# A change to a kernel

A Trainium2 kernel in Tile. Each change is traced through the code before it is run; then its result is given, and at the end why.

## The inputs

From the reference program:

~~~python
D_MODEL = 1024
BATCH = 1
SEQ = 512
DEPTH = 1
ROPE_THETA = 10000.0
NORM_EPS = 1e-6
GN_EPS = 1e-5
RET_HEADS = 4
RET_DK = 64
RET_DV = 128
RET_CHUNK = 128
NSA_HEADS = 8
NSA_KV_HEADS = 2
NSA_DK = 64
NSA_GROUP = NSA_HEADS // NSA_KV_HEADS
CMP_BLOCK = 32
CMP_STRIDE = 16
CMP_HID = 256
SLC_BLOCK = 64
SLC_TOPK = 16
SLC_LOCAL = 2
WINDOW = 512
NSA_QBLOCK = 128
SEL_BIG = 1e9
NEG = -1e30
D_RET = RET_HEADS * RET_DV
D_NSA = NSA_HEADS * NSA_DK
D_MIX = D_RET + D_NSA
RET_QK = RET_HEADS * RET_DK
NSA_KV = NSA_KV_HEADS * NSA_DK
NSA_GATES = 3 * NSA_HEADS
SPLITS = [RET_QK, RET_QK, D_RET, D_RET, D_NSA] + [NSA_KV] * 6 + [NSA_GATES]
IN_COLS = sum(SPLITS)
D_FF = 2816
CONV_WIDTH = 3
kernel_name = 'hybrid_retention_nsa_convffn_sandwich'
_drawn_inputs = setup_inputs
def setup_inputs(seed: int = 0) -> dict:
    key = jax.random.key(seed)
    ks = jax.random.split(key, 20)
    L = DEPTH
    def nrm(k, shape, scale):
        return jax.random.normal(k, shape, jnp.float32) * scale
    def gain(k, shape):
        return 1.0 + 0.02 * jax.random.normal(k, shape, jnp.float32)
    return {
        'x': nrm(ks[0], (BATCH, SEQ, D_MODEL), 1.0),
        'norm_mix_pre': gain(ks[1], (L, D_MODEL)),
        'w_in': nrm(ks[2], (L, D_MODEL, IN_COLS), D_MODEL ** -0.5),
        'ret_gn_w': gain(ks[3], (L, D_RET)),
        'cmp_k_pos': nrm(ks[4], (L, CMP_BLOCK, NSA_DK), 0.02),
        'cmp_k_w1': nrm(ks[5], (L, CMP_BLOCK * NSA_DK, CMP_HID), (CMP_BLOCK * NSA_DK) ** -0.5),
        'cmp_k_w2': nrm(ks[6], (L, CMP_HID, NSA_DK), CMP_HID ** -0.5),
        'cmp_v_pos': nrm(ks[7], (L, CMP_BLOCK, NSA_DK), 0.02),
        'cmp_v_w1': nrm(ks[8], (L, CMP_BLOCK * NSA_DK, CMP_HID), (CMP_BLOCK * NSA_DK) ** -0.5),
        'cmp_v_w2': nrm(ks[9], (L, CMP_HID, NSA_DK), CMP_HID ** -0.5),
        'w_out': nrm(ks[10], (L, D_MIX, D_MODEL), D_MIX ** -0.5),
        'norm_mix_post': gain(ks[11], (L, D_MODEL)),
        'norm_ffn_pre': gain(ks[12], (L, D_MODEL)),
        'ffn_w_up': nrm(ks[13], (L, D_MODEL, 2 * D_FF), D_MODEL ** -0.5),
        'ffn_conv': nrm(ks[14], (L, CONV_WIDTH, 2 * D_FF), CONV_WIDTH ** -0.5),
        'ffn_w_down': nrm(ks[15], (L, D_FF, D_MODEL), D_FF ** -0.5),
        'norm_ffn_post': gain(ks[16], (L, D_MODEL)),
    }
def setup_inputs(seed=0):
    import zlib
    import numpy as np
    out = dict(_drawn_inputs(seed))
    spreads = {}
    factors = {'ret_gn_w': 3.929,
     'cmp_k_pos': 64.0,
     'cmp_v_pos': 6.579,
     'norm_mix_post': 3.439,
     'norm_ffn_pre': 3.483,
     'norm_ffn_post': 17.482}
    for name, (base, spread) in spreads.items():
        noise = np.random.default_rng([zlib.crc32(name.encode()), seed]).standard_normal(out[name].shape)
        drawn = base * np.exp(spread * noise) if base else spread * noise
        out[name] = __import__('jax').numpy.asarray(drawn.astype(out[name].dtype))
    for name, factor in factors.items():
        out[name] = (out[name] * factor).astype(out[name].dtype)
    return out
~~~

## The kernel

This version passes the check below. Parts that the changes do not touch are left out, as marked.

~~~python
from contextlib import ExitStack
import numpy as np
import concourse.bacc as bacc
import concourse.bass as bass
import concourse.tile as tile
from concourse import mybir
F32 = mybir.dt.float32
F32R = mybir.dt.float32r
AF = mybir.ActivationFunctionType
ALU = mybir.AluOpType
AX = mybir.AxisListType
P = 128
D = 1024
S = 512
NT = 4
KT = 8
DFF = 2816
NF = DFF // P
NCMP = 31
NEG = -1e30
RH = 4
LOOKAHEAD = 2
TLS = False
SCALE = "ADAA"
ORDER = (0, 1, 2, 3)
QUANTA = (2, 3, 4, 5)
PRE = 6
def _rope_tables(pos, dim):
    inv = 1.0 / (10000.0 ** (np.arange(0, dim, 2, dtype=np.float32) / np.float32(dim)))
    ang = pos.astype(np.float32)[:, None] * inv.astype(np.float32)[None, :]
    c, s = np.cos(ang).astype(np.float32), np.sin(ang).astype(np.float32)
    return np.concatenate([c, c], 1), np.concatenate([-s, s], 1)
class _Pack:
    def __init__(self):
        self.parts, self.off, self.n = [], {}, 0
    def add(self, name, a):
        a = np.ascontiguousarray(a, dtype=np.float32).reshape(P, -1)
        self.off[name] = (self.n, a.shape[1])
        self.parts.append(a)
        self.n += a.shape[1]
    def array(self):
        return np.ascontiguousarray(np.concatenate(self.parts, 1))
def _constants():
    pk = _Pack()
    pk.add("ident", np.eye(P))
    c, s = _rope_tables(np.arange(S), 64)
    pk.add("C", c.reshape(NT, P, 64).transpose(1, 0, 2))
    pk.add("S", s.reshape(NT, P, 64).transpose(1, 0, 2))
    i = np.arange(P)
    tri = np.zeros((P, S))
# ... lines 51 to 64 left out
    cc, cs = _rope_tables(np.tile(end, 4), 64)
# ... lines 66 to 76 left out
    def kpack(m, n):
        k, c = m.shape
        return np.ascontiguousarray(m.reshape(k // (P * n), n, P, c).transpose(0, 2, 1, 3))
# ... lines 80 to 96 left out
    sm = _Pack()
# ... lines 98 to 107 left out
def _body(ctx, tc, io, out, soff, coff):
    nc = tc.nc
    cp = ctx.enter_context(tc.tile_pool(name="cp", bufs=1))
    st = ctx.enter_context(tc.tile_pool(name="st", bufs=4))
    gp = ctx.enter_context(tc.tile_pool(name="gp", bufs=1))
    pp = ctx.enter_context(tc.tile_pool(name="pp", bufs=1, space=bass.MemoryType.PSUM))
    act, dve, pool, sync = nc.scalar, nc.vector, nc.gpsimd, nc.sync
    class pe:
# ... lines 116 to 118 left out
        def note(i):
            if pe.anchor is not None:
                tc.add_manual_dep(i.ins, pe.anchor, mybir.DependencyInfo(
                    mybir.DependencyClass.NoSync, mybir.DependencyReason.DATA), reason="pace")
                pe.anchor = None
            pe.last = i.ins.name
            return i
        @staticmethod
        def matmul(*a, **k):
            return pe.note(nc.tensor.matmul(*a, **k))
        @staticmethod
        def transpose(*a, **k):
            return pe.note(nc.tensor.transpose(*a, **k))
    cnt = [0]
    def nm(s):
        cnt[0] += 1
        return f"{s}_{cnt[0]}"
    def s4(shape, dt=F32, n="s"):
        return gp.tile(shape, dt, name=nm(n), tag="s4", bufs=18)
    def k8(shape, dt=F32, n="k"):
        return gp.tile(shape, dt, name=nm(n), tag="k8", bufs=5)
    def s2(shape, dt=F32, n="t"):
        return gp.tile(shape, dt, name=nm(n), tag="s2", bufs=9)
    def pt(shape, n="P"):
        return gp.tile(shape, F32, name=nm(n), tag="P", bufs=8)
    def tiny(shape, n="y"):
        return gp.tile(shape, F32, name=nm(n), tag="tiny", bufs=16)
    def acc(n="acc"):
        return pp.tile([P, 512], F32, name=nm(n), tag="acc", bufs=4)
    def mps(n="m"):
        return pp.tile([P, 512], F32, name=nm(n), tag="m", bufs=3)
    def copy(o, i, scale=None):
        if scale is None:
            act.activation(o, i, AF.Copy)
        else:
            act.activation(o, i, AF.Copy, scale=scale)
    def f(ap):
        return ap.bitcast(F32)
    pieces = []
    for nme in ("w_rg", "w_k", "w_v"):
        pieces += [(io[nme][j], (2, io[nme].shape[3])) for j in range(4)]
    for j in range(4):
        pieces += [(io["w_nq"][j], (2, 512)), (io["w1k"][j], (4, 256)), (io["w1v"][j], (4, 256))]
    for nme in ("w_rqk", "w_rv", "wo0", "wo1"):
        pieces += [(io[nme][j], (2, 512)) for j in range(4)]
    pieces += [(io["wup"][i, gv], (KT, P)) for i in range(NF) for gv in range(2)]
    pieces += [(io["wdn"][k], (1, D)) for k in range(NF)]
    ready = []
    taken = [0]
    def lo_pool(i):
        return 24 <= i < 32
    def fetch():
        i = len(ready)
        if i >= len(pieces):
            return
        src, (a, b) = pieces[i]
        raw = st.tile([P, a, b], F32, name=nm("raw"), tag="raw", bufs=2)
        parts = [slice(q, q + 1) for q in range(a)] if i == 0 else [slice(0, a)]
        for q in parts:
            sync.dma_start(raw[:, q], src[:, q])
        wh = st.tile([P, a, b], F32R, name=nm("wh"), tag="wh", bufs=4)
        wl = st.tile([P, a, b], F32R, name=nm("wl"), tag="wl", bufs=4)
        eng = pool if lo_pool(i) else dve
        for q in parts:
            copy(wh[:, q], raw[:, q])
            eng.tensor_tensor(wl[:, q], raw[:, q], f(wh[:, q]), op=ALU.subtract)
        ready.append((wh, wl))
    def nextw():
        i = taken[0]
        taken[0] += 1
        while len(ready) < min(i + 1 + LOOKAHEAD, len(pieces)):
            fetch()
        return ready[i]
    sm = cp.tile([P, io["small"].shape[1]], F32, name="sm")
    act.dma_start(sm, io["small"])
    xh, xl = [], []
    nwo = soff["nw"][0]
    for j in range(4):
        raw = s4([P, 2, S], n="xraw")
        for a in range(2):
            sync.dma_start(raw[:, a, :], io["xT"][j, :, a, :])
        h, l = s4([P, 2, S], F32R, "xh"), s4([P, 2, S], F32R, "xl")
        for a in range(2):
            sc = sm[:, nwo + 2 * j + a:nwo + 2 * j + a + 1]
            copy(h[:, a, :], raw[:, a, :], scale=sc)
            dve.scalar_tensor_tensor(l[:, a, :], raw[:, a, :], sc, f(h[:, a, :]), op0=ALU.mult, op1=ALU.subtract)
        xh.append(h)
        xl.append(l)
        if len(ready) < 4:
            fetch()
    cn = cp.tile([P, io["consts"].shape[1]], F32, name="cn")
    sync.dma_start(cn, io["consts"])
    def C(name):
        o, n = coff[name]
        return cn[:, o:o + n]
    def M(name):
        o, n = soff[name]
        return sm[:, o:o + n]
    ident = C("ident")
    mhalf = cp.tile([P, 8], F32, name="mhalf")
    pool.memset(mhalf, -0.5)
    ropeC = C("C").rearrange("p (t d) -> p t d", t=NT)
    ropeS = C("S").rearrange("p (t d) -> p t d", t=NT)
    gnw = s2([P, 512], n="gnw")
    sync.dma_start(gnw, io["gnw"].to_broadcast([P, 512]))
    def rsqrt(o, var, n):
        pool.tensor_tensor(o, var, mhalf[:, :n], op=ALU.pow)
    ss = cp.tile([P, 4], F32, name="ss")
    rstd = cp.tile([P, 4], F32, name="rstd")
    nrstd = cp.tile([P, 4], F32, name="nrstd")
    ksr = cp.tile([P, 4, RH], F32, name="ksr")
    def input_norm():
        for t in range(NT):
            raw = s4([P, D], n="xnat")
            sync.dma_start(raw, io["x"][t * P:(t + 1) * P, :])
            act.activation(raw, raw, AF.Square, accum_out=ss[:, t:t + 1])
        dve.tensor_scalar(ss, ss, 1.0 / D, 1e-6, op0=ALU.mult, op1=ALU.add)
        rsqrt(rstd, ss, 4)
        dve.tensor_scalar(nrstd, rstd, -1.0, None, op0=ALU.mult)
        dve.tensor_tensor(ksr, rstd.unsqueeze(2).to_broadcast([P, 4, RH]),
                          C("ks").unsqueeze(1).to_broadcast([P, 4, RH]), op=ALU.mult)
    def mm3(o, ah, al, bh, bl, start, stop):
        pe.matmul(o, ah, bh, start=start, stop=False)
        pe.matmul(o, ah, bl, start=False, stop=False)
        pe.matmul(o, al, bh, start=False, stop=stop)
    def chunk(lh, ll, ncols, evac, fine=8):
        n = 0
        accs = [acc() for _ in range(NT)]
        for j in range(4):
            wh, wl = nextw()
            if j < 3:
                order = [(a, t) for a in range(2) for t in range(NT)]
            else:
                order = [(a, t) for t in range(NT) for a in range(2)]
            for a, t in order:
                ts = slice(t * P, (t + 1) * P)
                mm3(accs[t][:, :ncols], lh[j][:, a, ts], ll[j][:, a, ts], wh[:, a, :], wl[:, a, :],
                    j == 0 and a == 0, j == 3 and a == 1)
                n += 1
                if n % fine == 0 and n < 32:
                    yield
                if j == 3 and a == 1:
                    evac(t, accs[t])
        yield
    def rope(o, xr, nh, t, outdup=False, split=None, eng=dve):
        ct = ropeC[:, t, :].unsqueeze(1)
        st_ = ropeS[:, t, :].unsqueeze(1)
        a = s2([P, nh, 64], n="ra")
        b = s2([P, nh, 64], n="rb")
        eng.tensor_tensor(a, xr, ct.to_broadcast([P, nh, 64]), op=ALU.mult)
        eng.tensor_tensor(b[:, :, 0:32], xr[:, :, 32:64], st_[:, :, 0:32].to_broadcast([P, nh, 32]), op=ALU.mult)
# ... lines 270 to 273 left out
        elif split:
            for i, o in enumerate(split):
                eng.tensor_tensor(o.rearrange("p (h d) -> p h d", h=4), a[:, 4 * i:4 * i + 4, :],
                                  b[:, 4 * i:4 * i + 4, :], op=ALU.add)
        else:
            eng.tensor_tensor(o, a, b, op=ALU.add)
    def transpose4(src):
        m = mps("tp").rearrange("p (a b) -> p a b", a=4)
        for q in range(4):
            pe.transpose(m[:, q, :], src(q), ident)
        return m
    G = k8([P, NT, 512], n="G")
    def ev_rg(t, a):
        act.activation(G[:, t, :], a, AF.Silu, scale=rstd[:, t:t + 1])
        pool.tensor_tensor(G[:, t, :], G[:, t, :], gnw, op=ALU.mult)
    KH, KL = k8([P, 4, S], F32R, "KH"), k8([P, 4, S], F32R, "KL")
    TC = [k8([P, 16, 2, 2, 32], F32R, "Tc") for _ in range(2)]
    for kv in range(2):
        pool.memset(f(TC[kv][64:128, :, :, :, 31:32]), 0.0)
    pos = M("pos").rearrange("p (a j) -> p a j", a=2)
    def ev_k(t, a):
        ts = slice(t * P, (t + 1) * P)
        xr = s2([P, 4, 64], n="xr")
        copy(xr, a[:, 0:256].rearrange("p (h d) -> p h d", h=4), scale=rstd[:, t:t + 1])
        kcd = s2([P, 4, 2, 64], n="kcd")
        copy(kcd, a[:, 256:512].rearrange("p (h d) -> p h d", h=4).unsqueeze(2).to_broadcast([P, 4, 2, 64]),
             scale=rstd[:, t:t + 1])
        kd = s2([P, 4, 2, 64], n="kd")
        rope(kd, xr, 4, t, outdup=True)
        m = transpose4(lambda q: kd[:, q, :, :].rearrange("p a d -> p (a d)"))
        copy(KH[:, :, ts], m)
        dve.tensor_tensor(KL[:, :, ts], m, f(KH[:, :, ts]), op=ALU.subtract)
        m = transpose4(lambda q: kcd[:, q, :, :].rearrange("p a d -> p (a d)"))
        U = s2([P, 4, 8, 16], n="U")
        mv = m.rearrange("p (kv g) (n j) -> p kv (g n) j", kv=2, j=16)
# ... lines 309 to 311 left out
        for kv in range(2):
            for half in range(2):
# ... lines 314 to 316 left out
                n1 = 8 * t + 8 - half
                r = slice(64 * half, 64 * half + 64)
                src = U[r, 2 * kv:2 * kv + 2, u0:8, :]
                hi = TC[kv][r, :, 0, :, n0:n1].rearrange("p j g n -> p g n j")
                lo = TC[kv][r, :, 1, :, n0:n1].rearrange("p j g n -> p g n j")
                copy(hi, src)
                dve.tensor_tensor(lo, src, f(hi), op=ALU.subtract)
    VV = [s4([P, 2, 4, 2, 64], F32R, "VV") for _ in range(2)]
    gates = cp.tile([P, NT, 3, 8], F32, name="gates")
    def ev_v(t, a):
        av = a[:, 0:256].rearrange("p (h d) -> p h d", h=4)
        v = VV[t // 2][:, t % 2]
        copy(v[:, :, 0, :], av, scale=rstd[:, t:t + 1])
        dve.scalar_tensor_tensor(v[:, :, 1, :], av, rstd[:, t:t + 1], f(v[:, :, 0, :]), op0=ALU.mult, op1=ALU.subtract)
        g = gates[:, t].rearrange("p a b -> p (a b)")
        act.activation(g, a[:, 256:280], AF.Exp, scale=nrstd[:, t:t + 1])
        dve.tensor_scalar(g, g, 1.0, None, op0=ALU.add)
        dve.reciprocal(g, g)
    TQ = [s4([P, 4, 2, P], F32R, "TQ") for _ in range(NT)]
    def ev_nq(t, a):
        xr = s2([P, 8, 64], n="xr")
        copy(xr, a.rearrange("p (h d) -> p h d", h=8), scale=rstd[:, t:t + 1])
        qn = s2([P, 8, 64], n="qn")
        rope(qn, xr, 8, t)
        m = transpose4(lambda q: qn[:, 2 * q:2 * q + 2, :].rearrange("p a d -> p (a d)"))
        for e in range(2):
            r = slice(64 * e, 64 * e + 64)
            z = slice(64 - 64 * e, 128 - 64 * e)
            copy(TQ[t][r, :, e, :], m[r])
            dve.tensor_tensor(TQ[t][z, :, e, :], m[r], f(TQ[t][r, :, e, :]), op=ALU.subtract)
    KC = cp.tile([P, 2, 64], F32R, name="KC")
    VC = cp.tile([P, 2, 4, 2, 64], F32R, name="VC")
    pool.memset(f(VC), 0.0)
    cacc = []
    def compress_mm(kv, j4):
        if not cacc:
            cacc.extend([pp.tile([P, 512], F32, name=nm("cacc"), tag="pv", bufs=1), mps("cacc")])
        a = cacc[kv]
        wh, wl = nextw()
        for jj in range(4):
            j = 4 * j4 + jj
            lhs = TC[kv][:, j].rearrange("p a g n -> p (a g n)")
            pe.matmul(a[:, :256], lhs, wh[:, jj, :], start=j == 0, stop=False)
            pe.matmul(a[:, :256], lhs, wl[:, jj, :], start=False, stop=j == 15)
    def compress(kv):
# ... lines 362 to 389 left out
        else:
            hT = s2([P, 2, 2, 4, 32], n="hidT")
            for hc in range(2):
                src = m[:, hc * 64:hc * 64 + 64].rearrange("p (g n) -> p g n", g=2)
                dve.tensor_copy(hT[:, hc], src.unsqueeze(2).to_broadcast([P, 2, 4, 32]))
            o = mps("vc")
            for g in range(2):
                for hc in range(2):
# ... lines 398 to 400 left out
            for h in range(4):
                r = slice(32 * h, 32 * h + 32)
                copy(VC[r, :, h, 0, :], ov[r])
                dve.tensor_tensor(VC[r, :, h, 1, :], ov[r], f(VC[r, :, h, 0, :]), op=ALU.subtract)
    y32 = [s4([P, 2, S], n="y32") for _ in range(2)]
    cadd = C("cadd").rearrange("p (t n) -> p t n", t=NT)
    cmul = C("cmul").rearrange("p (t n) -> p t n", t=NT)
    mask = C("mask")
    class Unit:
        def __init__(self, g, qb):
            self.g, self.qb, self.N = g, qb, P * (qb + 1)
            self.qts = [TQ[qb][:, 2 * g + h // 2, h % 2, :] for h in range(4)]
            self.sums, self.rr, self.nmx = tiny([P, 12], "sums"), tiny([P, 12], "rr"), tiny([P, 8], "nmx")
            self.gt = gates[:, qb, :, 4 * g:4 * g + 4]
            self.Ps, self.pv = [None, None], None
        def gate(self, b):
            s = slice(4 * b, 4 * b + 4)
            r = self.rr[:, s]
            dve.tensor_scalar(r, self.sums[:, s], 1e-30, None, op0=ALU.max)
            dve.reciprocal(r, r)
            dve.tensor_tensor(r, r, self.gt[:, b, :], op=ALU.mult)
        def soft(self, b):
            N, Ps = self.N, []
            self.Ps[b] = Ps
            def score(h):
                m = mps("s")
                pe.matmul(m[:, :N], self.qts[h], KH[:, 2 * b + self.g, :N], start=True, stop=False)
                pe.matmul(m[:, :N], self.qts[h], KL[:, 2 * b + self.g, :N], start=False, stop=True)
                p_ = pt([P, N], n="P")
                c = 4 * b + h
                dve.tensor_tensor_reduce(p_, m[:, :N], mask[:, S - N:], scale=-0.125, scalar=3e38, op0=ALU.add,
                                         op1=ALU.min, accum_out=self.nmx[:, c:c + 1])
                act.activation(p_, p_, AF.Exp, bias=self.nmx[:, c:c + 1], scale=-1.0,
                               accum_out=self.sums[:, 4 + c:5 + c])
                Ps.append(p_)
                if h == 3:
                    self.gate(b + 1)
                    for i in range(4):
                        sc = self.rr[:, 4 * (b + 1) + i:4 * (b + 1) + i + 1]
                        if SCALE[i] == "A":
                            copy(Ps[i], Ps[i], scale=sc)
                        else:
                            dve.tensor_scalar(Ps[i], Ps[i], sc, None, op0=ALU.mult)
            return [lambda h=h: score(h) for h in range(4)]
        def out(self, b):
            if self.pv is None:
                self.pv = pp.tile([P, 512], F32, name=nm("pv"), tag="pv", bufs=1)
            Ps, parts = self.Ps[b], {}
            def trans(kb):
                m = transpose4(lambda h: Ps[h][:, kb * P:(kb + 1) * P])
                ph, pl = s2([P, 4, P], F32R, "ph"), s2([P, 4, P], F32R, "pl")
                copy(ph, m)
                dve.tensor_tensor(pl, m, f(ph), op=ALU.subtract)
                parts[kb] = ph, pl
            def pvmm(kb):
                ph, pl = parts[kb]
                v = VV[kb // 2][:, kb % 2, 2 * b + self.g].rearrange("p a d -> p (a d)")
                last = b == 1 and kb == self.qb
                pe.matmul(self.pv, v, ph.rearrange("p a b -> p (a b)"), start=b == 0 and kb == 0, stop=False)
                pe.matmul(self.pv, v, pl.rearrange("p a b -> p (a b)"), start=False, stop=last)
            seq = []
            for kb in range(self.qb + 1):
                seq.append(lambda kb=kb: trans(kb))
                if kb > 0:
                    seq.append(lambda kb=kb: pvmm(kb - 1))
            seq.append(lambda: pvmm(self.qb))
            return seq
        def csoft(self):
# ... lines 469 to 473 left out
            e = gp.tile([P, 4, 32], F32, name=nm("ce"), tag="ce", bufs=2)
# ... lines 475 to 484 left out
        def cout(self):
            m = mps("ct")
            pe.transpose(m[:, 0:P], self.e.rearrange("p h n -> p (h n)"), ident)
            ch = gp.tile([P, P], F32R, name=nm("ch"), tag="ch", bufs=2)
            cl = gp.tile([P, P], F32R, name=nm("cl"), tag="ch", bufs=2)
            copy(ch, m[:, 0:P])
            dve.tensor_tensor(cl, m[:, 0:P], f(ch), op=ALU.subtract)
            for h in range(4):
                vc = VC[:, self.g, h].rearrange("p a d -> p (a d)")
                for c in (ch, cl):
                    pe.matmul(self.pv[:, h * P:(h + 1) * P], vc, c, start=False, stop=False)
        def finish(self):
            g, ts = self.g, slice(self.qb * P, self.qb * P + P)
            lo = s2([64, 512], n="pvl")
            copy(lo, self.pv[64:128, :])
            for q in range(2):
                dve.tensor_tensor(y32[g][64 * q:64 * q + 64, :, ts],
                                  self.pv[0:64, 256 * q:256 * q + 256].rearrange("p (a b) -> p a b", a=2),
                                  lo[:, 256 * q:256 * q + 256].rearrange("p (a b) -> p a b", a=2), op=ALU.add)
    RN, RQ, RK, RV, rets, yns, rdefer = [], [], [], [], [], [], []
    def ret_alloc():
        RQ.append(s4([P, NT, 2, P], n="RQ"))
        RK.append(k8([P, NT, 2, 2, P], n="RK"))
        pool.memset(RK[0][0:64, :, :, 1, :], 0.0)
        pool.memset(RK[0][64:128, :, :, 0, :], 0.0)
        RV.append(k8([P, NT, 512], n="RV"))
        RN.append(s4([P, NT, 256], n="RN"))
    def ev_rqk(t, a):
        xr = s2([P, 8, 64], n="xr")
        copy(xr[:, 0:4, :], a[:, 0:256].rearrange("p (h d) -> p h d", h=4), scale=rstd[:, t:t + 1])
        dve.tensor_tensor(xr[:, 4:8, :], a[:, 256:512].rearrange("p (h d) -> p h d", h=4),
                          ksr[:, t, :].unsqueeze(2).to_broadcast([P, 4, 64]), op=ALU.mult)
        kn, qn = RN[0][:, t, :], s2([P, 256], n="rqn")
        rope(xr, xr, 8, t, split=(qn, kn), eng=pool)
        def later():
            m = transpose4(lambda q: (qn, kn)[q // 2][:, (q % 2) * P:(q % 2 + 1) * P])
            copy(RQ[0][:, t], m[:, 0:2, :])
            for q in range(2):
                r = slice(64 * q, 64 * q + 64)
                copy(RK[0][r, t, :, q, :], m[r, 2:4, :])
        rdefer.append(later)
    def ev_rv(t, a):
        copy(RV[0][:, t, :], a, scale=rstd[:, t:t + 1])
    yh, yl = [], []
    def y_alloc():
        for _ in range(4):
            yh.append(s4([P, 2, S], F32R, "yh"))
            yl.append(s4([P, 2, S], F32R, "yl"))
    ST = cp.tile([P, 2, 2, P], F32, name="ST")
    pool.memset(ST, 0.0)
    gC = C("gC")
    def ret_a(t):
        rq, rk, rv = RQ[0][:, t], RK[0][:, t], RV[0][:, t, :]
        m = mps("rs").rearrange("p (h i) -> p h i", h=4)
        for h in range(4):
            pe.matmul(m[:, h, :], rk[:, h // 2, h % 2, :], rq[:, h // 2, :], start=True, stop=True)
        yield
        sT = s2([P, 4, P], n="sT")
        dve.tensor_tensor(sT, m, C("rmask").unsqueeze(1).to_broadcast([P, 4, P]), op=ALU.mult)
        yield
        o = acc("ro").rearrange("p (h e) -> p h e", h=4)
        for h in range(4):
            pe.matmul(o[:, h, :], sT[:, h, :], rv[:, h * P:(h + 1) * P], start=True, stop=t == 0)
            if t > 0:
                pe.matmul(o[:, h, :], rq[:, h // 2, :], ST[:, h // 2, h % 2, :], start=False, stop=True)
        if t < 3:
            kvp = mps("kv").rearrange("p (a b e) -> p a b e", a=2, b=2)
            for p in range(2):
                pe.matmul(kvp[:, p].rearrange("p b e -> p (b e)"), RN[0][:, t, p * P:(p + 1) * P],
                          rv[:, 256 * p:256 * p + 256], start=True, stop=True)
            for q in range(2):
                r = slice(64 * q, 64 * q + 64)
                if t > 0:
                    dve.tensor_tensor(ST[r, :, q, :], kvp[r, :, q, :], ST[r, :, q, :], op=ALU.add)
                else:
                    dve.tensor_copy(ST[r, :, q, :], kvp[r, :, q, :])
            for p in range(2):
                dve.tensor_scalar(ST[:, p], ST[:, p], gC[:, p:p + 1], None, op0=ALU.mult)
        bs, mv = tiny([P, 4, 6], "bs"), tiny([P, 4, 2], "mv")
        for h in range(4):
            dve.bn_stats(bs[:, h, :], o[:, h, :])
            dve.bn_aggr(mv[:, h, :], bs[:, h, :])
        rs = tiny([P, 4], "rs")
        dve.tensor_tensor(rs, mv[:, :, 1], C("xi2"), op=ALU.mult)
        dve.tensor_scalar(rs, rs, 1e-5, None, op0=ALU.add)
        rsqrt(rs, rs, 4)
        pool.tensor_tensor(rs, rs, C("xi"), op=ALU.mult)
        gv = G[:, t, :].rearrange("p (h e) -> p h e", h=4)
        pool.tensor_tensor(gv, gv, rs.unsqueeze(2).to_broadcast([P, 4, P]), op=ALU.mult)
        rets.append((o, mv, gv))
    def ret_n(t):
        o, mv, gv = rets[t]
        yn = s2([P, 4, P], n="yn")
        yns.append(yn)
        for h in range(4):
            dve.scalar_tensor_tensor(yn[:, h, :], o[:, h, :], mv[:, h, 0:1], gv[:, h, :], op0=ALU.subtract,
                                     op1=ALU.mult)
    def ret_b(t):
        ts = slice(t * P, (t + 1) * P)
        m = transpose4(lambda q: yns[t][:, q, :])
        for p in range(2):
            copy(yh[p][:, :, ts], m[:, 2 * p:2 * p + 2, :])
            dve.tensor_tensor(yl[p][:, :, ts], m[:, 2 * p:2 * p + 2, :], f(yh[p][:, :, ts]), op=ALU.subtract)
    def y_nsa():
        for g in range(2):
            copy(yh[2 + g], y32[g])
            dve.tensor_tensor(yl[2 + g], y32[g], f(yh[2 + g]), op=ALU.subtract)
    def run(gen):
        for _ in gen:
            pass
    g0 = chunk(xh, xl, 512, ev_rg)
    next(g0)
    input_norm()
    run(g0)
    run(chunk(xh, xl, 512, ev_k))
    run(chunk(xh, xl, 280, ev_v))
    gn = chunk(xh, xl, 512, ev_nq)
    for j4 in range(4):
        next(gn)
        compress_mm(0, j4)
        compress_mm(1, j4)
    run(gn)
    ret_alloc()
    def filler():
        yield from chunk(xh, xl, 512, ev_rqk, fine=2)
        for i, _ in enumerate(chunk(xh, xl, 512, ev_rv, fine=2)):
            if rdefer and i % 2 == 1:
                rdefer.pop(0)()
            yield
        y_alloc()
        for i in range(NT + 2):
            if 0 <= i - 2:
                ret_b(i - 2)
            if 0 <= i - 1 < NT:
                ret_n(i - 1)
            if i < NT:
                yield from ret_a(i)
            yield
    fl = filler()
    def weave(seq, n):
        done = 0
        for i, op in enumerate(seq):
            op()
            mark = pe.last
            while done < n * (i + 1) // len(seq):
                pe.anchor = mark
                next(fl, None)
                pe.anchor = None
                done += 1
    def step(cur, prev):
        u, b = cur if cur else (None, 0)
        seq = list(u.soft(b)) if u else []
        if b == 1:
            seq.append(u.csoft)
        if prev is not None:
            w, c = prev
            o = w.out(c)
            if c == 1:
                o.insert(min(2, len(o) - 1), w.cout)
                o.append(w.finish)
            seq += o
        weave(seq, QUANTA[u.qb if u else 3])
    if True:
        for _ in range(PRE):
            next(fl)
        compress(0)
        compress(1)
        prev = None
        for qb in ORDER:
            for g in range(2):
                u = Unit(g, qb)
                for b in range(2):
                    step((u, b), prev)
                    prev = (u, b)
        step(None, prev)
        for _ in fl:
            pass
    y_nsa()
    wpost = s4([P, D], n="wpost")
    sync.dma_start(wpost, io["bcast"][0:1, :].to_broadcast([P, D]))
    wpre = s4([P, D], n="wpre")
    sync.dma_start(wpre, io["bcast"][1:2, :].to_broadcast([P, D]))
    mix = [s4([P, D], n="mix") for _ in range(NT)]
    sm2 = cp.tile([P, NT, 2], F32, name="sm2")
    junk = cp.tile([P, 512], mybir.dt.bfloat16, name="junk")
    def ev_wo0(t, a):
        act.activation(mix[t][:, 0:512], a, AF.Copy)
        act.activation(junk, a, AF.Square, accum_out=sm2[:, t, 0:1])
    run(chunk(yh, yl, 512, ev_wo0))
    w1p = [nextw() for _ in range(4)]
    h2h = [s4([P, 2, S], F32R, "h2h") for _ in range(4)]
    h2l = [s4([P, 2, S], F32R, "h2l") for _ in range(4)]
    x2 = []
    hns = [None] * NT
    def wo1(t):
        ts = slice(t * P, (t + 1) * P)
        a = acc("wo1")
        for j in range(4):
            for b in range(2):
                mm3(a, yh[j][:, b, ts], yl[j][:, b, ts], w1p[j][0][:, b, :], w1p[j][1][:, b, :],
                    j == 0 and b == 0, j == 3 and b == 1)
        act.activation(junk, a, AF.Square, accum_out=sm2[:, t, 1:2])
        r = tiny([P, 4], "r1")
        dve.tensor_tensor(r[:, 0:1], sm2[:, t, 0:1], sm2[:, t, 1:2], op=ALU.add)
        dve.tensor_scalar(r[:, 0:1], r[:, 0:1], 1.0 / D, 1e-6, op0=ALU.mult, op1=ALU.add)
        rsqrt(r[:, 1:2], r[:, 0:1], 1)
        xr = s4([P, D], n="xres")
        sync.dma_start(xr, io["x"][ts, :])
        x2.append(mix[t])
        m0, m1 = mix[t][:, 0:512], mix[t][:, 512:1024]
        dve.scalar_tensor_tensor(m0, m0, r[:, 1:2], wpost[:, 0:512], op0=ALU.mult, op1=ALU.mult)
        dve.scalar_tensor_tensor(m1, a, r[:, 1:2], wpost[:, 512:1024], op0=ALU.mult, op1=ALU.mult)
        dve.tensor_tensor(mix[t], mix[t], xr, op=ALU.add)
        act.activation(xr, mix[t], AF.Square, accum_out=r[:, 2:3])
# ... lines 699 to 702 left out
    def h2(t):
        ts = slice(t * P, (t + 1) * P)
        for q in range(2):
            m = transpose4(lambda k: hns[t][:, (4 * q + k) * P:(4 * q + k + 1) * P])
            for p in range(2):
                j = 2 * q + p
                copy(h2h[j][:, :, ts], m[:, 2 * p:2 * p + 2, :])
                dve.tensor_tensor(h2l[j][:, :, ts], m[:, 2 * p:2 * p + 2, :], f(h2h[j][:, :, ts]), op=ALU.subtract)
    cw = M("cw").rearrange("p (c w) -> p c w", w=3)
    acts = [k8([P, 4, S], n="act") for _ in range(5)]
    acts.append(s4([P, 2, S], n="act"))
    def up(a, w, c0, c1):
        wh, wl = w
        for k in range(KT):
            bh, bl = h2h[k // 2][:, k % 2, c0:c1], h2l[k // 2][:, k % 2, c0:c1]
            pe.matmul(a[:, c0:c1], wh[:, k, :], bh, start=k == 0, stop=False)
            pe.matmul(a[:, c0:c1], wh[:, k, :], bl, start=False, stop=False)
            pe.matmul(a[:, c0:c1], wl[:, k, :], bh, start=False, stop=k == KT - 1)
    def conv(a, i):
        v = s2([P, S], n="v")
        copy(v, a, scale=cw[:, i, 2:3])
        dve.scalar_tensor_tensor(v[:, 1:], a[:, :S - 1], cw[:, i, 1:2], v[:, 1:], op0=ALU.mult, op1=ALU.add)
        dve.scalar_tensor_tensor(v[:, 2:], a[:, :S - 2], cw[:, i, 0:1], v[:, 2:], op0=ALU.mult, op1=ALU.add)
        return v
    def glu(i, ag, av):
        g = conv(ag, i)
        act.activation(g, g, AF.Gelu_apprx_tanh)
        v = conv(av, NF + i)
        dve.tensor_tensor(acts[i // 4][:, i % 4, :], g, v, op=ALU.mult)
# ... lines 732 to 754 left out
    dacc += [[mps("d"), mps("d")], [mps("d"), pp.tile([P, 512], F32, name=nm("d"), tag="pv", bufs=1)]]
    TAIL = 4
    def split_act(k):
        src = acts[k // 4][:, k % 4, :]
        ah, al = s2([P, S], F32R, "ah"), s2([P, S], F32R, "al")
        copy(ah, src)
        dve.tensor_tensor(al, src, f(ah), op=ALU.subtract)
        return ah, al
    def down(t, k, A, W):
        ts = slice(t * P, (t + 1) * P)
        (ah, al), (wh, wl) = A, W
        for c in range(2):
            cs = slice(c * 512, c * 512 + 512)
            mm3(dacc[t][c], ah[:, ts], al[:, ts], wh[:, 0, cs], wl[:, 0, cs], k == 0, k == NF - 1)
    for k in range(NF - TAIL):
        W = nextw()
        A = split_act(k)
        for t in range(NT):
            down(t, k, A, W)
    tail = []
# ... lines 775 to 777 left out
        ts = slice(t * P, (t + 1) * P)
# ... lines 779 to 795 left out
def kernel(**inputs):
    from concourse.bass_utils import run_bass_kernel_spmd
    arrays, soff, coff = _layout(inputs)
    nc = bacc.Bacc("TRN2", target_bir_lowering=False, num_devices=1)
    io = {k: nc.dram_tensor(k, v.shape, F32, kind="ExternalInput").ap() for k, v in arrays.items()}
    out = nc.dram_tensor("out_0_dram", (S, D), F32, kind="ExternalOutput").ap()
    with tile.TileContext(nc, schedule_with_timeline_sim=TLS) as tc, ExitStack() as ctx:
        _body(ctx, tc, io, out, soff, coff)
    r = run_bass_kernel_spmd(nc, [arrays], core_ids=[0])
    return r.results[0]["out_0_dram"].reshape(1, S, D)
~~~

## The check

Each version is built for the chip and then run in the instruction-level simulator with its race detector on. The run must end, and the outputs must be finite and agree with the reference within bounds. A version can fail by a data race, a semaphore race, a deadlock, NaN or inf, wrong values, a read of memory that it has not written, or a refusal by the build. The simulator fills memory that was never written with NaN and refuses most reads of bytes that still belong to an earlier tile. Tile gives a tile its slot at its first write; tiles of one tag take their slots in the order in which the code first writes them, while other ready work may be reordered; a deadlock over slots is found when the kernel is built.

## Change 1, to the kernel above

~~~diff
--- before.py
+++ after.py
@@ -23,7 +23,7 @@
 TLS = False
 SCALE = "ADAA"
 ORDER = (0, 1, 2, 3)
-QUANTA = (2, 3, 4, 5)
+QUANTA = (3, 4, 5, 5)
 PRE = 6
 def _rope_tables(pos, dim):
     inv = 1.0 / (10000.0 ** (np.arange(0, dim, 2, dtype=np.float32) / np.float32(dim)))
@@ -138,9 +138,9 @@
     def k8(shape, dt=F32, n="k"):
         return gp.tile(shape, dt, name=nm(n), tag="k8", bufs=5)
     def s2(shape, dt=F32, n="t"):
-        return gp.tile(shape, dt, name=nm(n), tag="s2", bufs=9)
+        return gp.tile(shape, dt, name=nm(n), tag="s2", bufs=10)
     def pt(shape, n="P"):
-        return gp.tile(shape, F32, name=nm(n), tag="P", bufs=8)
+        return gp.tile(shape, F32, name=nm(n), tag="P", bufs=10)
     def tiny(shape, n="y"):
         return gp.tile(shape, F32, name=nm(n), tag="tiny", bufs=16)
     def acc(n="acc"):
@@ -155,12 +155,14 @@
     def f(ap):
         return ap.bitcast(F32)
     pieces = []
-    for nme in ("w_rg", "w_k", "w_v"):
+    for nme in ("w_k", "w_v"):
         pieces += [(io[nme][j], (2, io[nme].shape[3])) for j in range(4)]
     for j in range(4):
         pieces += [(io["w_nq"][j], (2, 512)), (io["w1k"][j], (4, 256)), (io["w1v"][j], (4, 256))]
-    for nme in ("w_rqk", "w_rv", "wo0", "wo1"):
+    for nme in ("w_rqk", "w_rv", "w_rg", "wo0", "wo1"):
         pieces += [(io[nme][j], (2, 512)) for j in range(4)]
+    nwo = len(pieces)
+    wide = set(range(nwo - 4, nwo)) | {nwo + 3}
     pieces += [(io["wup"][i, gv], (KT, P)) for i in range(NF) for gv in range(2)]
     pieces += [(io["wdn"][k], (1, D)) for k in range(NF)]
     ready = []
@@ -176,8 +178,12 @@
         parts = [slice(q, q + 1) for q in range(a)] if i == 0 else [slice(0, a)]
         for q in parts:
             sync.dma_start(raw[:, q], src[:, q])
-        wh = st.tile([P, a, b], F32R, name=nm("wh"), tag="wh", bufs=4)
-        wl = st.tile([P, a, b], F32R, name=nm("wl"), tag="wl", bufs=4)
+        if i in wide:
+            both = k8([P, 2, a, b], F32R, "wb")
+            wh, wl = both[:, 0], both[:, 1]
+        else:
+            wh = st.tile([P, a, b], F32R, name=nm("wh"), tag="wh", bufs=3)
+            wl = st.tile([P, a, b], F32R, name=nm("wl"), tag="wl", bufs=3)
         eng = pool if lo_pool(i) else dve
         for q in parts:
             copy(wh[:, q], raw[:, q])
@@ -192,14 +198,14 @@
     sm = cp.tile([P, io["small"].shape[1]], F32, name="sm")
     act.dma_start(sm, io["small"])
     xh, xl = [], []
-    nwo = soff["nw"][0]
+    nw0 = soff["nw"][0]
     for j in range(4):
         raw = s4([P, 2, S], n="xraw")
         for a in range(2):
             sync.dma_start(raw[:, a, :], io["xT"][j, :, a, :])
         h, l = s4([P, 2, S], F32R, "xh"), s4([P, 2, S], F32R, "xl")
         for a in range(2):
-            sc = sm[:, nwo + 2 * j + a:nwo + 2 * j + a + 1]
+            sc = sm[:, nw0 + 2 * j + a:nw0 + 2 * j + a + 1]
             copy(h[:, a, :], raw[:, a, :], scale=sc)
             dve.scalar_tensor_tensor(l[:, a, :], raw[:, a, :], sc, f(h[:, a, :]), op0=ALU.mult, op1=ALU.subtract)
         xh.append(h)
@@ -219,13 +225,14 @@
     pool.memset(mhalf, -0.5)
     ropeC = C("C").rearrange("p (t d) -> p t d", t=NT)
     ropeS = C("S").rearrange("p (t d) -> p t d", t=NT)
-    gnw = s2([P, 512], n="gnw")
+    gnw = cp.tile([P, 512], F32, name="gnw")
     sync.dma_start(gnw, io["gnw"].to_broadcast([P, 512]))
     def rsqrt(o, var, n):
         pool.tensor_tensor(o, var, mhalf[:, :n], op=ALU.pow)
     ss = cp.tile([P, 4], F32, name="ss")
     rstd = cp.tile([P, 4], F32, name="rstd")
     nrstd = cp.tile([P, 4], F32, name="nrstd")
+    hrstd = cp.tile([P, 4], F32, name="hrstd")
     ksr = cp.tile([P, 4, RH], F32, name="ksr")
     def input_norm():
         for t in range(NT):
@@ -235,22 +242,25 @@
         dve.tensor_scalar(ss, ss, 1.0 / D, 1e-6, op0=ALU.mult, op1=ALU.add)
         rsqrt(rstd, ss, 4)
         dve.tensor_scalar(nrstd, rstd, -1.0, None, op0=ALU.mult)
+        dve.tensor_scalar(hrstd, rstd, 0.5, None, op0=ALU.mult)
         dve.tensor_tensor(ksr, rstd.unsqueeze(2).to_broadcast([P, 4, RH]),
                           C("ks").unsqueeze(1).to_broadcast([P, 4, RH]), op=ALU.mult)
     def mm3(o, ah, al, bh, bl, start, stop):
         pe.matmul(o, ah, bh, start=start, stop=False)
         pe.matmul(o, ah, bl, start=False, stop=False)
         pe.matmul(o, al, bh, start=False, stop=stop)
-    def chunk(lh, ll, ncols, evac, fine=8):
+    def chunk(lh, ll, ncols, evac, fine=8, tail=1):
         n = 0
         accs = [acc() for _ in range(NT)]
-        for j in range(4):
-            wh, wl = nextw()
-            if j < 3:
-                order = [(a, t) for a in range(2) for t in range(NT)]
+        for j in range(5 - tail):
+            if j < 4 - tail:
+                W = {j: nextw()}
+                order = [(j, a, t) for a in range(2) for t in range(NT)]
             else:
-                order = [(a, t) for t in range(NT) for a in range(2)]
-            for a, t in order:
+                W = {q: nextw() for q in range(j, 4)}
+                order = [(q, a, t) for t in range(NT) for q in range(j, 4) for a in range(2)]
+            for j, a, t in order:
+                wh, wl = W[j]
                 ts = slice(t * P, (t + 1) * P)
                 mm3(accs[t][:, :ncols], lh[j][:, a, ts], ll[j][:, a, ts], wh[:, a, :], wl[:, a, :],
                     j == 0 and a == 0, j == 3 and a == 1)
@@ -282,10 +292,14 @@
         for q in range(4):
             pe.transpose(m[:, q, :], src(q), ident)
         return m
-    G = k8([P, NT, 512], n="G")
+    G = []
     def ev_rg(t, a):
-        act.activation(G[:, t, :], a, AF.Silu, scale=rstd[:, t:t + 1])
-        pool.tensor_tensor(G[:, t, :], G[:, t, :], gnw, op=ALU.mult)
+        g = G[0][:, t, :]
+        th = s2([P, 512], n="th")
+        act.activation(th, a, AF.Tanh, scale=hrstd[:, t:t + 1])
+        copy(g, a, scale=hrstd[:, t:t + 1])
+        dve.scalar_tensor_tensor(g, th, 1.0, g, op0=ALU.add, op1=ALU.mult)
+        pool.tensor_tensor(g, g, gnw, op=ALU.mult)
     KH, KL = k8([P, 4, S], F32R, "KH"), k8([P, 4, S], F32R, "KL")
     TC = [k8([P, 16, 2, 2, 32], F32R, "Tc") for _ in range(2)]
     for kv in range(2):
@@ -322,16 +336,15 @@
                 copy(hi, src)
                 dve.tensor_tensor(lo, src, f(hi), op=ALU.subtract)
     VV = [s4([P, 2, 4, 2, 64], F32R, "VV") for _ in range(2)]
-    gates = cp.tile([P, NT, 3, 8], F32, name="gates")
+    igates = cp.tile([P, NT, 3, 8], F32, name="igates")
     def ev_v(t, a):
         av = a[:, 0:256].rearrange("p (h d) -> p h d", h=4)
         v = VV[t // 2][:, t % 2]
         copy(v[:, :, 0, :], av, scale=rstd[:, t:t + 1])
         dve.scalar_tensor_tensor(v[:, :, 1, :], av, rstd[:, t:t + 1], f(v[:, :, 0, :]), op0=ALU.mult, op1=ALU.subtract)
-        g = gates[:, t].rearrange("p a b -> p (a b)")
+        g = igates[:, t].rearrange("p a b -> p (a b)")
         act.activation(g, a[:, 256:280], AF.Exp, scale=nrstd[:, t:t + 1])
         dve.tensor_scalar(g, g, 1.0, None, op0=ALU.add)
-        dve.reciprocal(g, g)
     TQ = [s4([P, 4, 2, P], F32R, "TQ") for _ in range(NT)]
     def ev_nq(t, a):
         xr = s2([P, 8, 64], n="xr")
@@ -411,29 +424,31 @@
             self.g, self.qb, self.N = g, qb, P * (qb + 1)
             self.qts = [TQ[qb][:, 2 * g + h // 2, h % 2, :] for h in range(4)]
             self.sums, self.rr, self.nmx = tiny([P, 12], "sums"), tiny([P, 12], "rr"), tiny([P, 8], "nmx")
-            self.gt = gates[:, qb, :, 4 * g:4 * g + 4]
+            self.gt = igates[:, qb, :, 4 * g:4 * g + 4]
             self.Ps, self.pv = [None, None], None
         def gate(self, b):
             s = slice(4 * b, 4 * b + 4)
             r = self.rr[:, s]
-            dve.tensor_scalar(r, self.sums[:, s], 1e-30, None, op0=ALU.max)
+            dve.scalar_tensor_tensor(r, self.sums[:, s], 1e-30, self.gt[:, b, :], op0=ALU.max, op1=ALU.mult)
             dve.reciprocal(r, r)
-            dve.tensor_tensor(r, r, self.gt[:, b, :], op=ALU.mult)
         def soft(self, b):
             N, Ps = self.N, []
             self.Ps[b] = Ps
-            def score(h):
-                m = mps("s")
-                pe.matmul(m[:, :N], self.qts[h], KH[:, 2 * b + self.g, :N], start=True, stop=False)
-                pe.matmul(m[:, :N], self.qts[h], KL[:, 2 * b + self.g, :N], start=False, stop=True)
-                p_ = pt([P, N], n="P")
-                c = 4 * b + h
-                dve.tensor_tensor_reduce(p_, m[:, :N], mask[:, S - N:], scale=-0.125, scalar=3e38, op0=ALU.add,
-                                         op1=ALU.min, accum_out=self.nmx[:, c:c + 1])
-                act.activation(p_, p_, AF.Exp, bias=self.nmx[:, c:c + 1], scale=-1.0,
-                               accum_out=self.sums[:, 4 + c:5 + c])
-                Ps.append(p_)
-                if h == 3:
+            n = max(1, 512 // N) if N <= 256 else 1
+            def score(h0):
+                m = mps("s")[:, :n * N].rearrange("p (h k) -> p h k", h=n)
+                pg = pt([P, n, N], n="P")
+                for i in range(n):
+                    pe.matmul(m[:, i, :], self.qts[h0 + i], KH[:, 2 * b + self.g, :N], start=True, stop=False)
+                    pe.matmul(m[:, i, :], self.qts[h0 + i], KL[:, 2 * b + self.g, :N], start=False, stop=True)
+                for i in range(n):
+                    c = 4 * b + h0 + i
+                    dve.tensor_tensor_reduce(pg[:, i, :], m[:, i, :], mask[:, S - N:], scale=-0.125, scalar=3e38,
+                                             op0=ALU.add, op1=ALU.min, accum_out=self.nmx[:, c:c + 1])
+                    act.activation(pg[:, i, :], pg[:, i, :], AF.Exp, bias=self.nmx[:, c:c + 1], scale=-1.0,
+                                   accum_out=self.sums[:, 4 + c:5 + c])
+                    Ps.append(pg[:, i, :])
+                if h0 + n == 4:
                     self.gate(b + 1)
                     for i in range(4):
                         sc = self.rr[:, 4 * (b + 1) + i:4 * (b + 1) + i + 1]
@@ -441,7 +456,7 @@
                             copy(Ps[i], Ps[i], scale=sc)
                         else:
                             dve.tensor_scalar(Ps[i], Ps[i], sc, None, op0=ALU.mult)
-            return [lambda h=h: score(h) for h in range(4)]
+            return [lambda h=h: score(h) for h in range(0, 4, n)]
         def out(self, b):
             if self.pv is None:
                 self.pv = pp.tile([P, 512], F32, name=nm("pv"), tag="pv", bufs=1)
@@ -501,6 +516,7 @@
                 dve.tensor_tensor(y32[g][64 * q:64 * q + 64, :, ts],
                                   self.pv[0:64, 256 * q:256 * q + 256].rearrange("p (a b) -> p a b", a=2),
                                   lo[:, 256 * q:256 * q + 256].rearrange("p (a b) -> p a b", a=2), op=ALU.add)
+            y_nsa(g, self.qb)
     RN, RQ, RK, RV, rets, yns, rdefer = [], [], [], [], [], [], []
     def ret_alloc():
         RQ.append(s4([P, NT, 2, P], n="RQ"))
@@ -509,6 +525,7 @@
         pool.memset(RK[0][64:128, :, :, 0, :], 0.0)
         RV.append(k8([P, NT, 512], n="RV"))
         RN.append(s4([P, NT, 256], n="RN"))
+        G.append(k8([P, NT, 512], n="G"))
     def ev_rqk(t, a):
         xr = s2([P, 8, 64], n="xr")
         copy(xr[:, 0:4, :], a[:, 0:256].rearrange("p (h d) -> p h d", h=4), scale=rstd[:, t:t + 1])
@@ -569,7 +586,7 @@
         dve.tensor_scalar(rs, rs, 1e-5, None, op0=ALU.add)
         rsqrt(rs, rs, 4)
         pool.tensor_tensor(rs, rs, C("xi"), op=ALU.mult)
-        gv = G[:, t, :].rearrange("p (h e) -> p h e", h=4)
+        gv = G[0][:, t, :].rearrange("p (h e) -> p h e", h=4)
         pool.tensor_tensor(gv, gv, rs.unsqueeze(2).to_broadcast([P, 4, P]), op=ALU.mult)
         rets.append((o, mv, gv))
     def ret_n(t):
@@ -585,18 +602,21 @@
         for p in range(2):
             copy(yh[p][:, :, ts], m[:, 2 * p:2 * p + 2, :])
             dve.tensor_tensor(yl[p][:, :, ts], m[:, 2 * p:2 * p + 2, :], f(yh[p][:, :, ts]), op=ALU.subtract)
-    def y_nsa():
-        for g in range(2):
-            copy(yh[2 + g], y32[g])
-            dve.tensor_tensor(yl[2 + g], y32[g], f(yh[2 + g]), op=ALU.subtract)
+    early = []
+    def y_nsa(g, qb):
+        if not yh:
+            early.append((g, qb))
+            return
+        ts = slice(qb * P, qb * P + P)
+        copy(yh[2 + g][:, :, ts], y32[g][:, :, ts])
+        dve.tensor_tensor(yl[2 + g][:, :, ts], y32[g][:, :, ts], f(yh[2 + g][:, :, ts]), op=ALU.subtract)
     def run(gen):
         for _ in gen:
             pass
-    g0 = chunk(xh, xl, 512, ev_rg)
+    g0 = chunk(xh, xl, 512, ev_k)
     next(g0)
     input_norm()
     run(g0)
-    run(chunk(xh, xl, 512, ev_k))
     run(chunk(xh, xl, 280, ev_v))
     gn = chunk(xh, xl, 512, ev_nq)
     for j4 in range(4):
@@ -605,13 +625,23 @@
         compress_mm(1, j4)
     run(gn)
     ret_alloc()
+    mix = []
+    sm2 = cp.tile([P, NT, 2], F32, name="sm2")
+    junk = cp.tile([P, 512], mybir.dt.bfloat16, name="junk")
+    def ev_wo0(t, a):
+        mix.append(s4([P, D], n="mix"))
+        copy(mix[t][:, 0:512], a)
+        act.activation(junk, a, AF.Square, accum_out=sm2[:, t, 0:1])
     def filler():
         yield from chunk(xh, xl, 512, ev_rqk, fine=2)
         for i, _ in enumerate(chunk(xh, xl, 512, ev_rv, fine=2)):
             if rdefer and i % 2 == 1:
                 rdefer.pop(0)()
             yield
+        yield from chunk(xh, xl, 512, ev_rg, fine=2)
         y_alloc()
+        for u in early:
+            y_nsa(*u)
         for i in range(NT + 2):
             if 0 <= i - 2:
                 ret_b(i - 2)
@@ -620,6 +650,7 @@
             if i < NT:
                 yield from ret_a(i)
             yield
+        yield from chunk(yh, yl, 512, ev_wo0, fine=2, tail=2)
     fl = filler()
     def weave(seq, n):
         done = 0
@@ -659,18 +690,10 @@
         step(None, prev)
         for _ in fl:
             pass
-    y_nsa()
     wpost = s4([P, D], n="wpost")
     sync.dma_start(wpost, io["bcast"][0:1, :].to_broadcast([P, D]))
     wpre = s4([P, D], n="wpre")
     sync.dma_start(wpre, io["bcast"][1:2, :].to_broadcast([P, D]))
-    mix = [s4([P, D], n="mix") for _ in range(NT)]
-    sm2 = cp.tile([P, NT, 2], F32, name="sm2")
-    junk = cp.tile([P, 512], mybir.dt.bfloat16, name="junk")
-    def ev_wo0(t, a):
-        act.activation(mix[t][:, 0:512], a, AF.Copy)
-        act.activation(junk, a, AF.Square, accum_out=sm2[:, t, 0:1])
-    run(chunk(yh, yl, 512, ev_wo0))
     w1p = [nextw() for _ in range(4)]
     h2h = [s4([P, 2, S], F32R, "h2h") for _ in range(4)]
     h2l = [s4([P, 2, S], F32R, "h2l") for _ in range(4)]
~~~

### Trace

1. The hunks, in the diff's order.
- `QUANTA` goes from (2, 3, 4, 5) to (3, 4, 5, 5): filler turns per weave.
- Tags: `s2` 9 to 10 slots, `P` 8 to 10.
- `pieces`: `w_rg` moves behind `w_rv`; `wide` names the four `wo1` pieces and piece `nwo + 3`.
- `fetch`: wide pieces take one `k8` tile; `wh` and `wl` fall from 4 slots to 3.
- `nwo` is renamed `nw0` in the x load. `gnw` moves to `cp`. `hrstd` is new.
- `chunk` gains `tail`: its last `tail` weight pieces run with t outermost.
- `G` becomes a list filled in `ret_alloc`; `ev_rg` forms silu from Tanh.
- `igates` keeps 1 + exp; `gate` multiplies before the reciprocal.
- `score` packs several heads in one bank and one `P` tile.
- `finish` calls `y_nsa(g, qb)` per unit, with an `early` list.
- The filler gains the `ev_rg` chunk and the `ev_wo0` chunk; `mix`, `sm2` and `junk` move up; the whole `y_nsa()` and the separate wo0 run are removed.

2. Space. `wh`/`wl` give back 2 x 4096 = 8192 bytes. `s2` adds 2048, `P` adds 2 x 2048 = 4096, `gnw` in `cp` adds 2048, `hrstd` about 32 padded. The net is about +32 bytes. `_constants` and `_layout` are partly left out, so the total cannot be formed; growth is tiny.

3. Piece order. Consumption is now k, v, (nq, w1k, w1v) x 4, rqk, rv, rg, wo0, wo1. The code runs `ev_k`, `ev_v`, `gn` with `compress_mm`, then the filler with rqk, rv, rg, wo0, then `w1p`. These match. `lo_pool` 24..31 now covers rv and rg: GpSimd subtracts on SBUF tiles, which is legal.

4. `chunk` loops. With `tail=1`, j = 0..2 take one piece each and j = 3 takes `{3}`, as before. With `tail=2`, `range(3)`: j = 0, 1 single, then j = 2 takes pieces 2 and 3, in the order t, q in (2, 3), a. The inner `for j, a, t` rebinds `j`, but the outer loop draws its next value from `range`. `start` falls at j = 0, a = 0 and `stop` at j = 3, a = 1, once per t.

5. `k8` slots. KH, KL, TC0, TC1 fill four; RK's memset takes the fifth; RV and G take the two TC slots, whose readers are the `compress_mm` matmuls traced earlier. Does `wb` find a slot? Taking `wo0[2]` and `wo0[3]` fetches `wo1[0]` and `wo1[1]`. RK, RV and G have their last readers in `ret_a(3)` and `ret_n(3)`, traced before the wo0 chunk, so those slots come free. The later `wb` tiles follow the end of attention. No cycle shows; lines 732 to 754 are left out.

6. `s4` slots. xh/xl 8, VV 2, TQ 4, RQ, RN, y32 2 make 18. The eight yh/yl tiles follow the rg chunk, the last reader of xh/xl. `mix` tiles follow RQ, RN, and TQ[0], TQ[1], all out of use by then.

7. Values. Tanh(x/2) and x/2 give (th + 1) * x/2 = x * sigmoid(x). In `gate`, 1/(sum * (1 + exp)) equals the old product. The packed score groups share a bank, but each head closes before the next head's `start=True`; the Trainium skill's PSUM page says that flag clears bits over the bank, not data, so earlier heads' finished sums survive.

8. The sharpest question: may the wo0 chunk in the filler read `yh[2 + g]` columns before `finish` has written them? Tile takes dependencies from traced order, so a read traced before its write gets no wait for it. The turns must be counted.

Turns of `fl`: a `fine=2` chunk yields at n = 2, 4, ..., 30 (15) and once at the end: 16. rqk, rv and rg give 48. The return loop: i = 0..3 give 2 from `ret_a` plus 1, so 12; i = 4 and 5 give 1 each. That is 62. The wo0 chunk covers turns 63 to 78: turn 62 + k runs n = 2k - 1 and 2k.

In wo0, n = 1..16 are j = 0, 1. Then t = 0 is n = 17..20, t = 1 is 21..24, t = 2 is 25..28, t = 3 is 29..32. For t = 3: n = 29, 30 read `yh[2]`, n = 31, 32 read `yh[3]` at columns 384:512. So turn 77 reads group 0 and turn 78 reads group 1 of block 3.

9. Turns spent. `PRE` spends 6. Each qb has four steps (two g, two b): 4 x 3 + 4 x 4 + 4 x 5 + 4 x 5 = 68. So 74 turns pass before `step(None, prev)`. Turns 71 to 74 touch t = 0 and 1, whose units finished long before. This part is safe.

10. The last step, with prev = unit (g = 1, qb = 3), b = 1. `out` gives trans0, trans1, pvmm0, trans2, pvmm1, trans3, pvmm2, pvmm3: 8 entries. `o.insert(min(2, len(o) - 1), w.cout)` makes 9 and `o.append(w.finish)` makes 10, with `finish` at i = 9. The quantum is `QUANTA[3]` = 5. The test `done < n * (i + 1) // len(seq)` is 5(i + 1)//10: one turn each after i = 1, 3, 5, 7, 9. Those are turns 75, 76, 77, 78, 79.

Turn 75 and 76 (t = 2): both units of qb = 2 are finished. Turn 77 (n = 29, 30): `yh[2]`, block 3; unit (0, 3) ended in the step of unit (1, 3), b = 0, so it is written.

Turn 78 comes after i = 7 (pvmm2), before pvmm3 and before `finish` at i = 9. It runs n = 31 and 32: `lh[3][:, a, ts]`, `ll[3][:, a, ts]` with t = 3. The sole writer of those bytes is `copy(yh[2 + g][:, :, ts], ...)` and the subtract after it in `y_nsa(1, 3)`, called from `finish`. That call has not been traced.

11. Might something else write these bytes? `ret_b` writes only `yh[p]` for p in 0, 1. `y_alloc` writes nothing. `early` holds only units finished before `y_alloc`. So the tile `yh[3]`, already placed by its earlier blocks, has columns 384:512 of both halves unwritten, in a slot an earlier `s4` tile used. `ev_wo0(3)` then evacuates the sum in that same turn.

12. A correction to step 9's label: the removed `y_nsa()` before `run(chunk(yh, ...))` was what put all writes before all reads; after the change only the turn count does, and it is one position short, at turn 78 against `finish` at i = 9.

13. Weighing. Steps 2 to 7 leave nothing standing. Step 10's read is fixed in trace order and independent of schedule: the matmuls read `yh[3]` and `yl[3]` block 3 before any write to them. The forecast is a refused read of unwritten or earlier-tile bytes; NaN or wrong values would be its next form were it not refused.

Verdict before the run: it reads memory that it has not written, or goes out of bounds (chance of passing: 4 in 100).

### Result

The version read memory that it had not written, or went out of bounds.

~~~text
RuntimeError: Attempt to read data for sbuf tensor yh_418_2114 (id: 334) accessed memory that's potentially conflicting with
  - xh_2_72 (line 137, 
~~~

## Trying a fix

Step 10 found it: turn 78 reads block 3 of `yh[3]` before `finish`. The message's `yh_418_2114` fits that tile, though its index is not printed; `xh_2_72`, allocated at line 137 by `s4`, is the first `xh`, an earlier holder of those bytes. The message is cut.

~~~diff
--- before.py
+++ after.py
@@ -675,5 +675,5 @@
                 o.append(w.finish)
             seq += o
-        weave(seq, QUANTA[u.qb if u else 3])
+        weave(seq, QUANTA[u.qb] if u else 4)
     if True:
         for _ in range(PRE):
~~~

The last step spends four turns over ten entries, by 4(i + 1)//10: turns 75 to 78 follow i = 2, 4, 7 and 9. Turn 78 now follows `finish`; turn 77 reads only `yh[2]`, written two steps earlier. Totals and slots stay as they are. Left are a second fault behind the first, in slots or in left-out lines, and the margin of exactly one turn. Chance of passing: 87 in 100.

The patched version passed the check.

The pass bears out that block 3 of `yh[3]` and `yl[3]` is now written before turn 78 reads it; values agree within the bounds, and the patched version was not run on a chip. The patch cures the fault and keeps wo0 in the filler. It gives up one filler turn before the last `finish`. The order still rests on turn counts with no turn to spare; lowering `PRE` to 5 would by the counts also put that read behind `finish`.

## Why change 1 failed

Tile takes dependencies from traced order, so a read traced before its write waits for no write. In the passing kernel the whole `y_nsa()` stood before `run(chunk(yh, ...))`, and that order protected every block. The change split the write into one call per unit and moved the reader into the filler, leaving only turn counts between them. A chip would multiply stale bytes and give wrong sums in block 3 (not run).

The trace in hindsight. Step 10 decided it, resting on the counts of steps 8 and 9; all recount the same. The result settles step 13's doubt over the form: a refused read of another tile's bytes. The version was built and reached the simulator, so its space fitted and no slot deadlock was found (steps 2, 5 and 6). The failing run does not test the values of step 7, but the patched version keeps those edits and passes in the simulator. Step 12 announces a correction to step 9, but step 9 needs none; what step 12 says of the removed `y_nsa()` holds. Step 2 rightly left the space total open, and step 5 rested in part on left-out lines.

To carry over. When a consumer is moved into a generator that is interleaved by turn counts, count, for each block it reads, the turn that makes the read against the position of the producer's write of that block, down to the final weave; an earlier whole-tile write may have been the only ordering.
